# A change to a kernel

A Trainium2 kernel in raw Bass. Each change is traced through the code before it is run; then its result is given, and at the end why.

## The inputs

From the reference program:

~~~python
D_MODEL = 1024
BATCH = 1
SEQ = 512
DEPTH = 2
N_MIXERS = 2
CHUNK = 64
RMS_EPS = 1e-6
RWKV_HEAD = 64
RWKV_HEADS = D_MODEL // RWKV_HEAD
DECAY_LORA = max(32, int(round(1.8 * D_MODEL ** 0.5 / 32)) * 32)
A_LORA = max(32, int(round(1.8 * D_MODEL ** 0.5 / 32)) * 32)
GATE_LORA = max(32, int(round(0.6 * D_MODEL ** 0.8 / 32)) * 32)
GN_EPS = 64e-5
N_SHIFT_MIX = 6
SGU_BLOCK = 128
D_SGU = D_MODEL
SGU_GROUPS = 8
SGU_GROUP_DIM = D_SGU // SGU_GROUPS
LN_EPS = 1e-5
D_FF = -(-8 * D_MODEL // (3 * 256)) * 256
N_A = (DEPTH + 1) // N_MIXERS + (0 if N_MIXERS == 2 else 0)
N_B = DEPTH // N_MIXERS
DEPTH_2 = 1
D_MIX = D_MODEL
MLA_HEADS = 4
MLA_NOPE = 128
MLA_ROPE = 64
MLA_QK = MLA_NOPE + MLA_ROPE
MLA_V = 128
MLA_Q_LORA = 384
MLA_KV_LORA = 256
DIFF_HEADS = 4
DIFF_DQK = 64
DIFF_DV = 2 * DIFF_DQK
IN_MLA = MLA_Q_LORA + MLA_KV_LORA + MLA_ROPE
IN_DIFF_Q = DIFF_HEADS * 2 * DIFF_DQK
IN_DIFF_V = DIFF_HEADS * DIFF_DV
IN_COLS = IN_MLA + 2 * IN_DIFF_Q + IN_DIFF_V
def setup_inputs(seed=0):
    out = dict(first_inputs(seed))
    for name, value in second_inputs(seed + 1).items():
        if name != "x":
            out[name + "_2"] = value
    return out
def setup_inputs(seed=0):
    import zlib
    import numpy as np
    out = dict(_drawn_inputs(seed))
    spreads = {}
    factors = {'rwkv_w1': 2.992,
     'rwkv_w2': 2.965,
     'rwkv_gn_b': 2.947,
     'sgu_b_in': 4.106,
     'sgu_ln_b': 7.747,
     'ada_b_2': 8.0,
     'norm1_g_2': 8.0,
     'mla_q_lat_g_2': 8.0,
     'mla_w_q_up_2': 8.0,
     'mla_kv_lat_g_2': 8.0,
     'mla_w_kv_up_2': 5.291,
     'mla_q_g_2': 8.0,
     'mla_k_g_2': 8.0,
     'diff_q_g_2': 8.0,
     'diff_k_g_2': 8.0,
     'diff_lq1_2': 64.0,
     'diff_lk1_2': 64.0,
     'diff_lq2_2': 8.0,
     'diff_lk2_2': 8.0,
     'diff_subln_g_2': 8.0,
     'norm2_g_2': 8.0,
     'peer_w_q_2': 5.805,
     'peer_sub_keys_2': 5.794,
     'peer_u_2': 6.44,
     'peer_v_2': 5.791}
    for name, (base, spread) in spreads.items():
        noise = np.random.default_rng([zlib.crc32(name.encode()), seed]).standard_normal(out[name].shape)
        drawn = base * np.exp(spread * noise) if base else spread * noise
        out[name] = __import__('jax').numpy.asarray(drawn.astype(out[name].dtype))
    for name, factor in factors.items():
        out[name] = (out[name] * factor).astype(out[name].dtype)
    return out
~~~

## The kernel

This version passes the check below. Parts that the changes do not touch are left out, as marked.

~~~python
from contextlib import ExitStack
import numpy as np
import concourse.bass as bass
from concourse import mybir
F32 = mybir.dt.float32
R32 = mybir.dt.float32r
U8 = mybir.dt.uint8
U32 = mybir.dt.uint32
BF16 = mybir.dt.bfloat16
ALU = mybir.AluOpType
ACT = mybir.ActivationFunctionType
AX = mybir.AxisListType
T = 512
D = 1024
NT = T // 128
KD = D // 128
BASE = 16512
KB = 1024
AT_X, AT_RAW, AT_SPLIT, AT_PHASE, AT_CONST = 0, 16, 32, 56, 194
AHEAD = 2
E_HALF = float(np.exp(-0.5))
LEVELS = (1, 2, 4, 8, 16, 32, 64)
VEC1 = (("ng00", 8), ("ng02", 8), ("ng10", 8), ("ng12", 8), ("mix", 48), ("w0", 8), ("a0", 8), ("kk", 8),
        ("ka", 8), ("rk", 8))
VEC2 = (("bin", 8), ("adab", 48), ("n1", 8), ("n2", 8), ("qlat", 3), ("kvlat", 2), ("qg", 1), ("kg", 1),
        ("subln", 1), ("c", 8))
class Tok:
    def __init__(self, queue, at):
        self.queue, self.at = queue, at
class Landed:
    def __init__(self, sem, value):
        self.sem, self.value = sem, value
class DmaSem:
    def __init__(self, sem):
        self.sem, self.value = sem, 0
def flat(w):
    if w is None:
        return []
    if isinstance(w, (Tok, Landed)):
        return [w]
    return [y for x in w for y in flat(x)]
class Queue:
    def __init__(self, sem, chained=False):
        self.sem, self.items, self.named, self.chained = sem, [], set(), chained
    def __call__(self, fn, *args, w=None, **kw):
        waits = flat(w)
        if self.chained and self.items:
            waits.append(self.last())
        for t in waits:
            if isinstance(t, Tok):
                t.queue.named.add(t.at)
        tok = Tok(self, len(self.items))
        self.items.append((fn, args, kw, waits, None))
        return tok
    def dma(self, fn, out, in_, dsem, w=None):
        tok = self(fn, out, in_, w=w)
        self.items[-1] = self.items[-1][:4] + (dsem.sem,)
        dsem.value += 16
        return Landed(dsem.sem, dsem.value)
    def last(self):
        return Tok(self, len(self.items) - 1)
    def count(self):
        self.rank, n = {}, 0
        for i in sorted(self.named):
            n += 1
            self.rank[i] = n
    def flush(self, eng):
        seen = {}
        for i, (fn, args, kw, waits, dsem) in enumerate(self.items):
            need = {}
            for t in waits:
                sem, value = (t.queue.sem, t.queue.rank[t.at]) if isinstance(t, Tok) else (t.sem, t.value)
                if need.get(id(sem), (sem, 0))[1] < value:
                    need[id(sem)] = (sem, value)
            for k, (sem, value) in need.items():
                if seen.get(k, 0) < value:
                    eng.wait_ge(sem, value)
                    seen[k] = value
            ins = fn(*args, **kw)
            if dsem is not None:
                ins.then_inc(dsem, 16)
            elif i in self.named:
                ins.then_inc(self.sem, 1)
class Place:
    def __init__(self, ap, dsem=None):
        self.ap, self.free, self.dsem = ap, [], dsem
class Turns:
    def __init__(self, places):
        self.places, self.n = places, 0
    def get(self):
        p = self.places[self.n % len(self.places)]
        self.n += 1
        return p
def program(nc, I, out, ctx, first="rwkv", last="peer"):
    def sem(name):
        return ctx.enter_context(nc.semaphore(name))
    M, SP = Queue(sem("s_pe")), Queue(sem("s_sp"))
    S, V, G = (Queue(sem(n), chained=True) for n in ("s_act", "s_dve", "s_pool"))
    pe, act, dve, pool, sp = nc.tensor, nc.scalar, nc.vector, nc.gpsimd, nc.sync
    def place(name, kb, shape, dt=F32):
        return nc.alloc_sbuf_tensor_at(name, shape, dt, offset=BASE + kb * KB)
    X = place("x_rows", AT_X, [128, 4, D])[:, :, :]
    raws = Turns([Place(place(f"raw{i}", AT_RAW + 4 * i, [128, 1024])[:, :], DmaSem(sem(f"s_w{i}")))
                  for i in range(4)])
    splits = Turns([Place([place(f"w{n}{i}", AT_SPLIT + 8 * i + 4 * h, [128, 1024], R32)[:, :]
                           for h, n in enumerate("hl")]) for i in range(3)])
    views = {}
    def f(kb, cols):
        if (kb, cols) not in views:
            views[kb, cols] = place(f"f{kb}_{cols}", AT_PHASE + kb, [128, cols])
        return views[kb, cols][:, :]
    def fF(kb, k=8):
        return f(kb, k * 512).rearrange("p (k t) -> p k t", k=k)
    def fT(kb):
        return f(kb, 4 * D).rearrange("p (t d) -> p t d", t=4)
    def pair(name, kb, k):
        return [place(f"{name}_{n}", AT_PHASE + kb + 2 * k * h, [128, k, 512], R32)[:, :, :]
                for h, n in enumerate("hl")]
    psum = Turns([Place(ctx.enter_context(nc.psum_tensor(f"bank{i}", [128, 512], F32))[:, :]) for i in range(8)])
    at_c = [AT_CONST * KB]
    def sb(name, shape, dt=F32):
        size = int(np.prod(shape[1:])) * (1 if dt == U8 else 4)
        t = nc.alloc_sbuf_tensor_at(name, shape, dt, offset=BASE + at_c[0])
        at_c[0] += -(-size // 32) * 32
        return t
    ident = sb("ident", [128, 128])
    bones = sb("bones", [128, 128])
    vec1 = sb("vec1", [128, 128])
# ... lines 129 to 142 left out
    loads = {
        "ng00": I["norm_gains"][0, 0], "ng02": I["norm_gains"][0, 2], "ng10": I["norm_gains"][1, 0],
        "ng12": I["norm_gains"][1, 2], "w0": I["rwkv_w0"][0], "a0": I["rwkv_a0"][0],
        "mix": I["rwkv_mix"][0].rearrange("a d -> (a d)"),
        "kk": I["rwkv_k_k"][0], "ka": I["rwkv_k_a"][0], "rk": I["rwkv_r_k"][0].rearrange("h n -> (h n)"),
        "bin": I["sgu_b_in"][0, 0:D], "adab": I["ada_b_2"][0], "n1": I["norm1_g_2"][0], "n2": I["norm2_g_2"][0],
# ... lines 149 to 162 left out
    for v, dst in enumerate((vec1, vec2)):
# ... lines 164 to 166 left out
        b.free = [vec_ready]
    vec_ready = V(dve.tensor_copy, masks[:, :, :].rearrange("p a b -> p (a b)"), extra[:, 256:1536], w=c_all)
    extra_free = vec_ready
    def vec(name, k):
        v, at = stacks[name]
        return (vec1, vec2)[v][:, at + k:at + k + 1]
    def bcol(dst, vector, dsem, w):
        return SP.dma(sp.dma_start, dst, vector.partition_broadcast(128), dsem, w=w)
    turn = [0]
    def evac(out_, in_, w, scale=None):
        turn[0] += 1
        if turn[0] % 2:
            if scale is None:
                return S(act.copy, out_, in_, w=w)
            return S(act.activation, out_, in_, ACT.Copy, scale=scale, w=w)
        if scale is None:
            return V(dve.tensor_copy, out_, in_, w=w)
        return V(dve.tensor_scalar, out_, in_, scale, None, ALU.mult, w=w)
# ... lines 185 to 205 left out
        dst = slot.ap[0:rn, 0:kn * gw].rearrange("p (k n) -> p k n", k=kn)
# ... lines 207 to 215 left out
        slot.free = [th, tl]
        staged.append((hi, lo, [th, tl], two))
    def chunk(i):
        while len(staged) < min(i + 1 + AHEAD, len(chunks)):
            fetch()
        return staged[i]
    later = []
    def gemm(kind, operand, take, deps):
        rows, groups, split = plans[taken[0]]
        taken[0] += 1
# ... lines 226 to 259 left out
    def two_parts(src, parts, k, w, eng=None):
        th = S(act.copy, parts[0][:, k, :], src, w=w)
        return [th, V(dve.tensor_tensor, parts[1][:, k, :], src, parts[0][:, k, :].bitcast(F32), ALU.subtract,
                      w=[w, th])]
    def rows_of(n):
        return [(r, min(128, n - r)) for r in range(0, n, 128)]
    def rstd(cols, n, eps, w, view=None):
        c = small[:, cols] if view is None else view
        t = V(dve.tensor_scalar, c, c, 1.0 / n, eps, ALU.mult, ALU.add, w=w)
        t = S(act.sqrt, c, c, w=t)
        return V(dve.reciprocal, c, c, w=t)
    def rms_rows(src, n, junk, at, w):
        for tt in range(NT):
            t = S(act.activation, junk, src(tt), ACT.Square, accum_out=small[:, at + tt:at + tt + 1],
                  w=[w(tt) if callable(w) else w, ])
        return rstd(slice(at, at + NT), n, 1e-6, t)
    def to_fm(src, nft, dst, gain, w, take=None):
        out_ = []
        for ft in range(nft):
# ... lines 279 to 288 left out
        return out_
    def split_take(dst, gain, shift=None, tmp=None, w=None):
        tw = [Place(x) for x in tmp] if tmp else None
        def take(ft, b, t):
            g = gain(ft) if gain else 1.0
            if shift is None:
                th = S(act.activation, dst[0][:, ft, :], b, ACT.Copy, scale=g, w=[t, w])
                return [th, V(dve.scalar_tensor_tensor, dst[1][:, ft, :], b, g, dst[0][:, ft, :].bitcast(F32),
                              ALU.mult, ALU.subtract, w=[t, th])]
            p = tw[ft % 2]
            e = V(dve.tensor_scalar, p.ap, b, g, shift(ft), ALU.mult, ALU.add, w=[t, p.free])
            p.free = two_parts(p.ap, dst, ft, [e, w])
            split_take.done[ft] = p.free
            return e
        return take
    split_take.done = {}
    def norm_rows(x, tmp, w):
        r = rms_rows(lambda tt: x[:, tt, :], D, tmp[:, 0, :], 0, w)
        return [V(dve.tensor_scalar, tmp[:, tt, :], x[:, tt, :], small[:, tt:tt + 1], None, ALU.mult, w=r)
                for tt in range(NT)]
    def norm_fm(x, tmp, dst, gain, w, shift=None, temps=None):
        ts = norm_rows(x, tmp, w)
        take = split_take(dst, gain, shift, temps)
        got = to_fm(lambda tt, ft: tmp[:, tt, ft * 128:(ft + 1) * 128], KD, None, None, lambda tt: ts[tt], take)
        return [split_take.done[k] for k in range(KD)] if shift is not None else got
    gb = {"free0": None, "free1": None}
    def post_add(h, junk, h_done, gvec, x_w):
        gt = bcol(gb0[:, :], gvec, s_g0, gb["free0"])
        r = rms_rows(lambda tt: h[:, tt, :], D, junk, 0, h_done)
        ts = []
        for tt in range(NT):
            t = V(dve.scalar_tensor_tensor, h[:, tt, :], h[:, tt, :], small[:, tt:tt + 1], gb0[:, :],
                  ALU.mult, ALU.mult, w=[r, gt])
            ts.append(V(dve.tensor_tensor, X[:, tt, :], X[:, tt, :], h[:, tt, :], ALU.add, w=[t, x_w]))
        gb["free0"] = ts[-1]
        return ts
    def ffn_plan(i):
        for g0 in range(0, 2816, 512):
            for W in (I["ffn_w_gate"][i], I["ffn_w_up"][i]):
                plan(W, rows_of(D), g0, min(g0 + 512, 2816))
        plan(I["ffn_w_down"][i], rows_of(2816), 0, D)
    def ffn(i, x_done):
# ... lines 331 to 339 left out
        for g0 in range(0, nf * 128, 512):
            def gate(j, m, b, t, g0=g0):
                j += g0 // 128
                at[j] = p = tmp.get()
                ready[j] = S(act.activation, p.ap, b, ACT.Silu, w=[t, p.free])
                return ready[j]
            def up(j, m, b, t, g0=g0):
                j += g0 // 128
                p = at[j]
                e = V(dve.tensor_tensor, p.ap, p.ap, b, ALU.mult, w=[t, ready[j]])
                ready[j] = p.free = two_parts(p.ap, a2, j, e)
                return e
# ... lines 352 to 354 left out
        done = [[] for _ in range(NT)]
        last = [ready[j] for j in range(nf)]
        def take(tt, n0, n, b, t):
            e = evac(o[:, tt, n0:n0 + n], b, [t, last])
            done[tt].append(e)
            return e
        gemm("T", lambda k: (a2[0][:, k, :], a2[1][:, k, :]), take, lambda k: ready[k])
        return post_add(o, f(0, D), lambda tt: [done[tt], M.last()], I["norm_gains"][i, 3], x_done)
    def rwkv_plan():
        W = I["rwkv_w_rkv"][0]
        plan(W[1], rows_of(D), 0, D)
        plan(W[0], rows_of(D), 0, D)
        for n, width in (("w", 64), ("a", 64)):
            plan(I[f"rwkv_{n}1"][0], rows_of(D), 0, width)
            plan(I[f"rwkv_{n}2"][0], rows_of(width), 0, D, split=False)
        plan(I["rwkv_g1"][0], rows_of(D), 0, 160)
        plan(W[2], rows_of(D), 0, D)
        plan(I["rwkv_g2"][0], rows_of(160), 0, D, split=False)
        plan(I["rwkv_w_o"][0], rows_of(D), 0, D)
    def rwkv(x_done):
# ... lines 375 to 390 left out
        def mixed(i):
            ts = []
            for k in range(KD):
                p = mt.get()
                e = V(dve.scalar_tensor_tensor, p.ap, xx[:, k, :], vec("mix", i * 8 + k), h[:, k, :],
                      ALU.mult, ALU.add, w=[xd[k], p.free])
                e = two_parts(p.ap, xs, k, [e, xs_free[k]])
                p.free = e
                ts.append(e)
            return ts
        def xs_of(k):
            return xs[0][:, k, :], xs[1][:, k, :]
        def to(dst, toks, w=None):
            def take(j, m, b, t):
                toks[j] = evac(dst[:, j, :], b, [t, w])
                return toks[j]
            return take
        rt, kt, vt, wt, at, gt = {}, {}, {}, {}, {}, {}
        lo = [gb0[:, 0:512], gb0[:, 512:1024]]
        lof = [None]
        def project(i, take, kind="F"):
            ts = mixed(i)
            reads = gemm(kind, xs_of, take, lambda k: ts[k])
            for k in range(KD):
                xs_free[k] = [reads[k]]
        def lora(i, width, mid):
            mid_rows = gb1[:, 0:4 * width].rearrange("p (t n) -> p t n", t=4)
            got = {}
            def t1(tt, n0, n, b, t):
                got[tt] = S(act.copy, mid_rows[:, tt, :], b, w=[t, lof[0]])
                return got[tt]
# ... lines 422 to 431 left out
        def expand(width, md, take):
            rows = rows_of(width)
            gemm("F", lambda k: lo[k][0:rows[k][1], :], take, lambda k: md[k])
            lof[0] = [M.last()]
# ... lines 436 to 442 left out
        def keys(k):
            a = V(dve.tensor_scalar, ta[:, k, :], k_[:, k, :], vec("kk", k), None, ALU.mult, w=kt[k])
            c = S(act.activation, pt_[0], ta[:, k, :], ACT.Square, w=[a, tf[0]])
            b = psum.get()
            m = M(pe.matmul, b.ap, bones[:, :], pt_[0], start=True, stop=True, w=[c, b.free])
            c = S(act.sqrt, pt_[1], b.ap, w=m)
            b.free = [c]
            c = V(dve.tensor_scalar, pt_[1], pt_[1], 1e-12, None, ALU.max, w=c)
            c = V(dve.reciprocal, pt_[1], pt_[1], w=c)
            tf[0] = dn[k] = [m, V(dve.tensor_tensor, ta[:, k, :], ta[:, k, :], pt_[1], ALU.mult, w=c)]
# ... lines 453 to 493 left out
        def fin_w(j, m, b, t):
            e = S(act.activation, lw[:, j, :], b, ACT.Sigmoid, bias=vec("w0", j), w=t)
            wt[j] = V(dve.tensor_scalar, lw[:, j, :], lw[:, j, :], -E_HALF, None, ALU.mult, w=e)
            return e
        def fin_a(j, m, b, t):
            at[j] = S(act.activation, aa[:, j, :], b, ACT.Sigmoid, bias=vec("a0", j), w=[t, x_read])
            return at[j]
# ... lines 501 to 509 left out
        def take_v(tt, n0, n, b, t):
            vt[(tt, n0)] = evac(v_[:, tt, n0:n0 + n], b, [t, [dn[k] for k in range(KD)]])
            return vt[(tt, n0)]
# ... lines 513 to 523 left out
        def turn_bk(c):
            for src, dst, name in ((ba, bkT[c % 2][0], "b"), (ka, bkT[c % 2][1], "k")):
                for half in range(2):
                    b = psum.get()
                    for q in range(4):
                        t = M(pe.transpose, b.ap[:, q * 128:(q + 1) * 128],
                              src[:, half * 4 + q, c * 128:(c + 1) * 128], ident[:, :], w=[alld, b.free])
                    tr[name, c, half] = evac(dst[:, half * 512:(half + 1) * 512], b.ap, [t, bk_free[c % 2]])
                    b.free = [tr[name, c, half]]
        ST = f(128, 1024).rearrange("p (k v) -> p k v", k=8)
# ... lines 534 to 542 left out
        def mk(i):
            return masks[:, i, :].unsqueeze(1).to_broadcast([128, 4, 128])
        STRICT, INCL, M1T = 7, 8, 9
        idb = ident[:, :].unsqueeze(1).to_broadcast([128, 4, 128])
        free = [None, None]
# ... lines 548 to 550 left out
        for ch in range(4):
            cs = slice(ch * 128, (ch + 1) * 128)
            turn_bk(ch)
            for gp in range(2):
                pairs = range(4 * gp, 4 * gp + 4)
                have = [{}, {}]
                for q in range(2):
                    B = Tq[q]
# ... lines 559 to 571 left out
                for q in range(2):
                    B = Tq[q]
# ... lines 574 to 579 left out
                for li in range(1, len(LEVELS)):
                    for q in range(2):
                        B = Tq[q]
# ... lines 583 to 588 left out
                    for q in range(2):
                        B = Tq[q]
# ... lines 591 to 597 left out
                    for q in range(2):
                        B = Tq[q]
# ... lines 600 to 691 left out
        def take_g(ft, b, t):
            p = gy.get()
            e = V(dve.tensor_tensor, p.ap, b, gg[:, ft, :], ALU.mult, w=[t, gdone, p.free, gt[ft]])
            yd[ft] = p.free = two_parts(p.ap, yF, ft, [e, gdone])
            return e
# ... lines 697 to 699 left out
        def take_o(tt, n0, n, b, t):
            e = evac(o[:, tt, n0:n0 + n], b, [t, gdone])
            od[tt].append(e)
            return e
# ... lines 704 to 706 left out
    def sgu_plan():
        plan(I["sgu_w_in"][0], rows_of(D), D, 2 * D)
        plan(I["sgu_w_in"][0], rows_of(D), 0, D)
        plan(I["sgu_w_out"][0], rows_of(D), 0, D)
# ... lines 711 to 738 left out
        def take_u(j, m, b, t):
            ud[j] = S(act.activation, u[:, j, :], b, ACT.Gelu, bias=vec("bin", j), w=[t, start])
            return ud[j]
# ... lines 742 to 744 left out
        def take_v(tt, n0, n, b, t):
            p = btmp.get()
            e = V(dve.tensor_tensor, p.ap, b, bb0[:, n0 - D:n0 - D + n], ALU.add, w=[t, bl, p.free, start])
            vd[tt, n0 - D] = S(act.activation, v[:, tt, n0 - D:n0 - D + n], p.ap, ACT.Gelu, w=[e, start])
            p.free = [vd[tt, n0 - D]]
            return e
# ... lines 751 to 769 left out
        us = []
# ... lines 771 to 782 left out
        def take_o(tt, n0, n, b, t):
            e = evac(o[:, tt, n0:n0 + n], b, t)
            od[tt].append(e)
            return e
# ... lines 787 to 789 left out
    def ada_plan():
        for g in range(12):
            plan(I["ada_w_2"][0], rows_of(D), g * 512, g * 512 + 512, split=False)
    def ada():
# ... lines 794 to 813 left out
        b.free = [e]
# ... lines 815 to 818 left out
        return V(dve.scalar_tensor_tensor, small[:, 312:320], mod[:, 32:40], 1.0, vec2[:, a2:a2 + 8], ALU.add,
                 ALU.mult, w=e), x
    def gate_rows(dst, col, w):
        out_ = []
        for hf in range(2):
            b = psum.get()
            for i in range(4):
                k = hf * 4 + i
                t = M(pe.matmul, b.ap[:, i * 128:(i + 1) * 128], mod[:, col + k:col + k + 1].to_broadcast([128, 128]),
                      ident[:, :], start=True, stop=True, w=[w, b.free])
            e = V(dve.tensor_copy, dst[:, hf * 512:(hf + 1) * 512], b.ap, w=t)
            b.free = [e]
            out_.append(e)
        return out_
    def attn_plan():
        plan(I["w_in_2"][0], rows_of(D), 0, 2240)
        plan(I["mla_w_q_up_2"][0], rows_of(384), 0, 768)
        plan(I["mla_w_kv_up_2"][0], rows_of(256), 0, 1024)
        plan(I["w_out_2"][0], rows_of(D), 0, D)
    def attn(x_done, md):
        hF = pair("attnh", 0, 8)
# ... lines 840 to 845 left out
        def take_p(tt, n0, n, b, t):
            e = evac(pj[:, tt, n0:n0 + n], b, [t, start])
            pd[tt].append(e)
            return e
# ... lines 850 to 860 left out
        for dst, src in ((gq, I["diff_q_g_2"][0]), (gk, I["diff_k_g_2"][0]), (gm, I["mla_q_g_2"][0, 128:192]),
                         (gmk, I["mla_k_g_2"][0, 128:192]), (lam[:, 0:64], I["diff_lq1_2"][0]),
                         (lam[:, 64:128], I["diff_lk1_2"][0]), (lam[:, 128:192], I["diff_lq2_2"][0]),
                         (lam[:, 192:256], I["diff_lk2_2"][0])):
            ml = SP.dma(sp.dma_start, dst, src.partition_broadcast(128), s_m, w=start)
        e = V(dve.tensor_tensor, lam[:, 0:64], lam[:, 0:64], lam[:, 64:128], ALU.mult, w=ml)
        e2 = V(dve.tensor_tensor, lam[:, 128:192], lam[:, 128:192], lam[:, 192:256], ALU.mult, w=ml)
        e = V(dve.reduce_sum, ls[:, 0:1], lam[:, 0:64], AX.X, w=e)
        e2 = V(dve.reduce_sum, ls[:, 1:2], lam[:, 128:192], AX.X, w=e2)
# ... lines 870 to 880 left out
        e2 = rstd(None, 256, 1e-6, e2, view=rs[:, :, 1])
# ... lines 882 to 895 left out
        def take_q(tt, n0, n, b, t):
            e = evac(qt_[:, tt, n0:n0 + n], b, [t, start])
            td[tt].append(e)
            return e
        def take_kv(tt, n0, n, b, t):
            e = evac(kv[:, tt, n0:n0 + n], b, [t, start])
            td[tt].append(e)
            return e
# ... lines 904 to 927 left out
            def bc(v_, n, m):
                return v_.unsqueeze(2).to_broadcast([128, n, m])
# ... lines 930 to 1058 left out
        fence = [M.last(), md_]
# ... lines 1060 to 1066 left out
        def take_x(tt, n0, n, b, t):
            e = V(dve.tensor_tensor, tmp[:, tt, n0:n0 + n], b, gb0[:, n0:n0 + n], ALU.mult, w=[t, g1, fence])
            xn[tt].append(V(dve.tensor_tensor, X[:, tt, n0:n0 + n], X[:, tt, n0:n0 + n], tmp[:, tt, n0:n0 + n],
                            ALU.add, w=[e, x_done]))
            return e
# ... lines 1072 to 1074 left out
    def peer_plan():
        plan(I["peer_w_q_2"][0], rows_of(D), 0, 2048)
    def peer(x_done, md):
        hF = pair("peerh", 0, 8)
# ... lines 1079 to 1087 left out
        for g in range(4):
            b = psum.get()
            for i in range(4):
                t = M(pe.transpose, b.ap[:, i * 128:(i + 1) * 128], kn_[:, g * 4 + i, :], ident[:, :],
                      w=[kl, b.free])
            e = evac(kT[:, g * 4:g * 4 + 4, :], b.ap.rearrange("p (a b) -> p a b", a=4), t)
# ... lines 1094 to 1096 left out
        def take_q(j, m, b, t):
            qd[j] = evac(qF[:, j, :], b, [t, start])
            return qd[j]
        gemm("F", lambda k: (hF[0][:, k, :], hF[1][:, k, :]), take_q, lambda k: hd[k])
        A5 = f(80, 4096)
        sc = A5[:, 0:2048].rearrange("p (s n) -> p s n", s=16)
        o = [2048]
        def take(n):
            o[0] += n
            return A5[:, o[0] - n:o[0]]
# ... lines 1107 to 1118 left out
        trs = [gb0[:, 144 + i * 128:272 + i * 128] for i in range(3)]
        it = SP.dma(sp.dma_start, gb0[:, 0:128], I["k_iota"].partition_broadcast(128), s_g0, w=[gb["free0"], start])
        stage = [f(96 + 16 * i, 4096).rearrange("p (j t) -> p j t", j=128) for i in range(2)]
        s_st = [DmaSem(sem(f"s_st{i}")) for i in range(2)]
        stf = [start, start]
        Gd = nc.dram_tensor("coefs", [16, 128, 128 * 32], F32, kind="Internal").ap()
        oh = Turns([Place((f(128 + i, 128), f(128 + i, 256)[:, 128:256])) for i in range(8)])
        for p in oh.places:
            p.free = flat(start)
        prev = None
        prev_t = None
        written = []
        for tt in range(NT):
            sd = []
            for g in range(4):
                b = psum.get()
                for i in range(4):
                    s = g * 4 + i
                    t = M(pe.matmul, b.ap[:, i * 128:(i + 1) * 128], qF[:, s, tt * 128:(tt + 1) * 128], kT[:, s, :],
                          start=True, stop=True, w=[qd[s], kd, b.free])
                e = S(act.copy, sc[:, g * 4:g * 4 + 4, :], b.ap.rearrange("p (a b) -> p a b", a=4),
                      w=[t, prev, start])
                b.free = [e]
# ... lines 1142 to 1146 left out
                i0, i1 = si[:, s * 16:s * 16 + 8].bitcast(U32), si[:, s * 16 + 8:s * 16 + 16].bitcast(U32)
                a = V(dve.max, m0, sc[:, s, :], w=w0)
                a2 = V(dve.max_index, i0, m0, sc[:, s, :], w=a)
                a = V(dve.match_replace, sc[:, s, :], m0, sc[:, s, :], -3.0e38, w=a2)
                a = V(dve.max, m1, sc[:, s, :], w=a)
                ms.append(V(dve.max_index, i1, m1, sc[:, s, :], w=a))
            a = V(dve.tensor_copy, sif, si.bitcast(U32), w=ms[-1])
            s4 = sv.rearrange("p (h s n) -> p h s n", h=8, s=2)
            f4 = sif.rearrange("p (h s n) -> p h s n", h=8, s=2)
            fr = []
            for h in range(8):
                ch = cand[:, h * 256:(h + 1) * 256]
                c3 = ch.rearrange("p (a b) -> p a b", a=16)
# ... lines 1160 to 1162 left out
                i0, i1 = fp[:, h * 16:h * 16 + 8].bitcast(U32), fp[:, h * 16 + 8:h * 16 + 16].bitcast(U32)
                b_ = V(dve.max, m0, ch, w=b_)
                b_ = V(dve.max_index, i0, m0, ch, w=b_)
                b_ = V(dve.match_replace, ch, m0, ch, -3.0e38, w=b_)
                b_ = V(dve.max, m1, ch, w=b_)
                fr.append(V(dve.max_index, i1, m1, ch, w=b_))
            fpu = fp.bitcast(U32)
            au, bu = fa.bitcast(U32), fb.bitcast(U32)
            x1 = V(dve.tensor_single_scalar, au, fpu, 4, ALU.logical_shift_right, w=fr[-1])
            x2 = V(dve.tensor_single_scalar, bu, fpu, 15, ALU.bitwise_and, w=fr[-1])
            x1 = V(dve.tensor_copy, fa, au, w=x1)
            x2 = V(dve.tensor_copy, fb, bu, w=x2)
            c4 = cand.rearrange("p (h k a) -> p h k a", h=8, k=16)
            e = fr[-1]
            for src, half, dst, xw in ((fa, 0, ii, x1), (fb, 1, jj, x2)):
                s3 = src.rearrange("p (h k) -> p h k", h=8)
                for h in range(8):
                    c3 = cand[:, h * 256:(h + 1) * 256].rearrange("p (k a) -> p k a", k=16)
                    e1 = V(dve.tensor_tensor, c3, s3[:, h, :].unsqueeze(2).to_broadcast([128, 16, 16]),
                           iob.unsqueeze(1).to_broadcast([128, 16, 16]), ALU.is_equal, w=[e, xw, it])
                    e1 = V(dve.tensor_tensor, c3, c3, f4[:, h, half, :].unsqueeze(1).to_broadcast([128, 16, 16]),
                           ALU.mult, w=[e1, a])
                e = V(dve.tensor_reduce, dst, cand.rearrange("p (k a) -> p k a", a=16), AX.X, ALU.add, w=e1)
            ije = e
            fv3 = fv.rearrange("p (h k) -> p h k", h=8)
            sw3 = sw.rearrange("p (h k) -> p h k", h=8)
            g3 = gt_.rearrange("p (h k) -> p h k", h=8)
            y = V(dve.tensor_tensor, sw3, fv3, fv3[:, :, 0:1].to_broadcast([128, 8, 16]), ALU.subtract,
                  w=[fr[-1], prev])
            y = S(act.activation, sw, sw, ACT.Exp, w=y)
# ... lines 1193 to 1195 left out
            b = psum.get()
            for i, src in enumerate((ii, jj, gt_)):
                t = M(pe.transpose, b.ap[:, i * 128:(i + 1) * 128], src, ident[:, :], w=[ije, y, b.free])
            te = V(dve.tensor_copy, gb0[:, 144:528], b.ap[:, 0:384], w=[t, prev_t, it])
            b.free = [te]
            prev = [t, y, te]
            for part in range(4):
                sp_ = part % 2
                for q in range(0, 32, 4):
                    b = psum.get()
                    for x in range(4):
                        c = part * 32 + q + x
                        p = oh.get()
                        oi, oj = p.ap
                        on, eng = (G, pool) if c % 4 == 0 else (V, dve)
                        a1 = on(eng.tensor_scalar, oi, iot, trs[0][:, c:c + 1], 0.0, ALU.is_equal, ALU.add,
                                w=[te, it, p.free])
                        a2 = V(dve.tensor_scalar, oj, iot, trs[1][:, c:c + 1], trs[2][:, c:c + 1], ALU.is_equal,
                               ALU.mult, w=[te, it, p.free])
                        t = M(pe.matmul, b.ap[:, x * 128:(x + 1) * 128], oi, oj, start=True, stop=True,
                              w=[a1, a2, b.free])
                        p.free = [t]
                    e = S(act.copy, stage[sp_][:, :, q:q + 4].rearrange("p j t -> p t j"),
                          b.ap.rearrange("p (t j) -> p t j", t=4), w=[t, stf[sp_]])
                    b.free = [e]
                prev_t = [a1, a2, G.last()]
                wd = SP.dma(sp.dma_start, Gd[tt * 4 + part], stage[sp_].rearrange("p j t -> p (j t)"), s_st[sp_], w=e)
                stf[sp_] = [wd]
                written.append(wd)
        fence = [written, M.last(), V.last(), S.last(), G.last(), start]
        NG = 64
        def slots(kb, n, name, cols):
            return Turns([Place(f(kb + q * cols // 256, cols), DmaSem(sem(f"{name}{q}"))) for q in range(n)])
        Ub, Vb, Gb = slots(48, 3, "s_u", 1024), slots(60, 3, "s_v", 1024), slots(72, 2, "s_gd", 2048)
        gl = Turns([Place(f(88 + 2 * q, 512)) for q in range(2)])
        Cb = Turns([Place([place(f"coef{n}{q}", AT_PHASE + 92 + 8 * q + 4 * h, [128, 1024], R32)[:, :]
                           for h, n in enumerate("hl")]) for q in range(2)])
        Tb = Turns([Place([place(f"ut{n}{q}", AT_PHASE + 108 + 8 * q + 4 * h, [128, 1024], R32)[:, :]
                           for h, n in enumerate("hl")]) for q in range(2)])
        Vs = Turns([Place([place(f"vs{n}{q}", AT_RAW + 8 * q + 4 * h, [128, 1024], R32)[:, :]
                           for h, n in enumerate("hl")]) for q in range(5)])
        for r in (Ub, Vb, Gb, Tb, Cb, Vs, gl):
            for p in r.places:
                p.free = flat(fence)
        Y = fT(32)
        z = [G(pool.memset, Y[:, tt, :], 0.0, w=fence) for tt in range(NT)]
        yt = {(tt, n): z[tt] for tt in range(NT) for n in range(2)}
        Ud = I["peer_u_2"][0].rearrange("(i j) d -> i j d", j=128)
        Vd = I["peer_v_2"][0].rearrange("(i j) d -> i j d", j=128)
        pend = None
        def outputs(c, vs, cd):
            for n in range(2):
                for tt in range(NT):
                    b = psum.get()
                    for x in range(2):
                        v, vw = vs[x]
                        for i, (cp, vp) in enumerate(((0, 0), (0, 1), (1, 0))):
                            t = M(pe.matmul, b.ap, c.ap[cp][:, x * 512 + tt * 128:x * 512 + (tt + 1) * 128],
                                  v.ap[vp][:, n * 512:(n + 1) * 512], start=x == 0 and i == 0,
                                  stop=x == 1 and i == 2, w=[b.free, vw, cd[x]])
                    e = V(dve.tensor_tensor, Y[:, tt, n * 512:(n + 1) * 512], Y[:, tt, n * 512:(n + 1) * 512], b.ap,
                          ALU.add, w=[t, yt[tt, n]])
                    yt[tt, n] = e
                    b.free = [e]
            c.free = vs[0][0].free = vs[1][0].free = [t]
        def loads(g):
            if g % 2 == 0:
                gd_ = Gb.get()
                loads.gd = gd_, SP.dma(sp.dma_start, gd_.ap.rearrange("p (h x) -> p h x", h=16),
                                       Gd.rearrange("h i x -> i h x")[:, :, 64 * g:64 * g + 128], gd_.dsem,
                                       w=gd_.free)
            us, vs = [], []
            for x in range(2):
                u = Ub.get()
                us.append((u, SP.dma(sp.dma_start, u.ap, Ud[:, 2 * g + x, :], u.dsem, w=u.free)))
                v = Vb.get()
                vl = SP.dma(sp.dma_start, v.ap, Vd[:, 2 * g + x, :], v.dsem, w=v.free)
                p = Vs.get()
                t1 = G(pool.tensor_copy, p.ap[0], v.ap, w=[vl, p.free])
                t2 = G(pool.tensor_tensor, p.ap[1], v.ap, p.ap[0].bitcast(F32), ALU.subtract, w=[vl, t1, p.free])
                v.free = [t1, t2]
                vs.append((p, [t1, t2]))
            return us, vs
        for g in range(NG):
            us, vs = loads(g)
            gd_, gld = loads.gd
            c = Cb.get()
            g4 = gd_.ap.rearrange("p (h j t) -> p j h t", h=16, j=4)
            cd, tts = [], []
            for x in range(2):
                tb = Tb.get()
                u, ul = us[x]
                es = []
                for hf in range(2):
                    b = psum.get()
                    hs = slice(hf * 512, (hf + 1) * 512)
                    for i in range(4):
                        k = hf * 4 + i
                        t = M(pe.transpose, b.ap[:, i * 128:(i + 1) * 128], u.ap[:, k * 128:(k + 1) * 128],
                              ident[:, :], w=[ul, b.free])
                    e = S(act.copy, tb.ap[0][:, hs], b.ap, w=[t, tb.free])
                    e2 = V(dve.tensor_tensor, tb.ap[1][:, hs], b.ap, tb.ap[0][:, hs].bitcast(F32), ALU.subtract,
                           w=[t, e, tb.free])
                    b.free = [e, e2]
                    es.append([e, e2])
                u.free = [t]
                tts.append((tb, es))
            for x in range(2):
                tb, es = tts[x]
                b = psum.get()
                for k in range(KD):
                    for i, (up, hp) in enumerate(((0, 0), (0, 1), (1, 0))):
                        t = M(pe.matmul, b.ap, tb.ap[up][:, k * 128:(k + 1) * 128], hF[hp][:, k, :],
                              start=k == 0 and i == 0, stop=k == 7 and i == 2, w=[es[k // 4], b.free])
                tb.free = [t]
                gp_ = gl.get()
                e = S(act.activation, gp_.ap, b.ap, ACT.Gelu, w=[t, gp_.free])
                b.free = [e]
                e = V(dve.tensor_tensor, gp_.ap.rearrange("p (h t) -> p h t", h=16),
                      gp_.ap.rearrange("p (h t) -> p h t", h=16), g4[:, 2 * (g % 2) + x], ALU.mult, w=[e, gld])
                gd_.free = [e]
                xs_ = slice(x * 512, (x + 1) * 512)
                e1 = S(act.copy, c.ap[0][:, xs_], gp_.ap, w=[e, c.free])
                e2 = V(dve.tensor_tensor, c.ap[1][:, xs_], gp_.ap, c.ap[0][:, xs_].bitcast(F32), ALU.subtract,
                       w=[e1, e, c.free])
                gp_.free = [e1, e2]
                cd.append([e1, e2])
            if pend is not None:
                outputs(*pend)
            pend = (c, vs, cd)
        outputs(*pend)
        for tt in range(NT):
            a = V(dve.tensor_tensor, Y[:, tt, :], Y[:, tt, :], gb1[:, :], ALU.mult, w=[yt[tt, 0], yt[tt, 1], g2])
            a = V(dve.tensor_tensor, X[:, tt, :], X[:, tt, :], Y[:, tt, :], ALU.add, w=a)
            fins.append(a)
        return fins[-4:]
    fins = []
    stages = ["rwkv", "ffn0", "sgu", "ffn1", "attn", "peer"]
    run = stages[stages.index(first):stages.index(last) + 1]
    xd = SP.dma(sp.dma_start, X, I["x"][0].rearrange("(t p) d -> p t d", p=128), s_x)
    xd = [xd, vec_ready]
    for s in run:
        if s == "attn" or (s == "peer" and "attn" not in run):
            ada_plan()
        if s[:3] == "ffn":
            ffn_plan(int(s[3]))
        else:
            {"rwkv": rwkv_plan, "sgu": sgu_plan, "attn": attn_plan, "peer": peer_plan}[s]()
    md = None
    for s in run:
        if s in ("attn", "peer") and md is None:
            md = ada()
        if s == "rwkv":
# ... lines 1349 to 1353 left out
        elif s == "peer":
            xd = peer(xd, md)
        else:
            xd = ffn(int(s[3]), xd)
    od = SP.dma(sp.dma_start, out[0].rearrange("(t p) d -> p t d", p=128), X, s_o, w=xd)
    SP(sp.nop, w=od)
    for q in (M, S, V, G, SP):
        q.count()
    block = ctx.enter_context(nc.Block())
    @block.tensor
    def _(eng):
        M.flush(eng)
    @block.scalar
    def _(eng):
        S.flush(eng)
    @block.vector
    def _(eng):
        V.flush(eng)
    @block.gpsimd
    def _(eng):
        G.flush(eng)
    @block.sync
    def _(eng):
        SP.flush(eng)
# ... lines 1378 to 1397 left out
def kernel(**inputs):
# ... lines 1399 to 1402 left out
    for name, a in list(inputs.items()) + list(constants().items()):
        a = np.ascontiguousarray(a)
        arrays[f"in_{name}"] = a
        aps[name] = nc.dram_tensor(f"in_{name}", a.shape, mybir.dt.from_np(a.dtype), kind="ExternalInput").ap()
    out = nc.dram_tensor("out_0", (1, T, D), F32, kind="ExternalOutput").ap()
# ... lines 1408 to 1412 left out
~~~

## The check

Each version is built for the chip and then run in the instruction-level simulator with its race detector on. The run must end, and the outputs must be finite and agree with the reference within bounds. A version can fail by a data race, a semaphore race, a deadlock, NaN or inf, wrong values, a read of memory that it has not written, or a refusal by the build. The simulator fills memory that was never written with NaN and refuses most reads of bytes that still belong to an earlier tile. The race detector takes semaphore waits and drains, with what follows from them, as order. Queue order serves between TensorE's matmuls and transposes, except in the row-tile case below; on another engine it does not order a compute instruction's write after an earlier compute instruction's read, whatever the distance. It also counts as data races, when nothing orders them, two engines on one PSUM bank and 32-partition quadrant, reads included; two matmuls from different row tiles of one tiling mode into one bank and quadrant; and two Pool instructions in which different Q7 cores both read or both write the same 16 partitions, the cores being counted from each operand's start partition. A wait on an engine's compute instruction covers its earlier compute instructions. Most reads of SBUF or PSUM bytes last written under another tensor's name are refused, padding included.

## Change 1, to the kernel above

~~~diff
--- before.py
+++ after.py
@@ -18,6 +18,7 @@
 KB = 1024
 AT_X, AT_RAW, AT_SPLIT, AT_PHASE, AT_CONST = 0, 16, 32, 56, 194
 AHEAD = 2
+NEARLY = 96
 E_HALF = float(np.exp(-0.5))
 LEVELS = (1, 2, 4, 8, 16, 32, 64)
 VEC1 = (("ng00", 8), ("ng02", 8), ("ng10", 8), ("ng12", 8), ("mix", 48), ("w0", 8), ("a0", 8), ("kk", 8),
@@ -41,24 +42,27 @@
     return [y for x in w for y in flat(x)]
 class Queue:
     def __init__(self, sem, chained=False):
-        self.sem, self.items, self.named, self.chained = sem, [], set(), chained
+        self.sem, self.items, self.named, self.chained, self.done = sem, [], set(), chained, None
     def __call__(self, fn, *args, w=None, **kw):
         waits = flat(w)
-        if self.chained and self.items:
-            waits.append(self.last())
+        if self.chained and self.done is not None:
+            waits.append(self.done)
         for t in waits:
             if isinstance(t, Tok):
                 t.queue.named.add(t.at)
-        tok = Tok(self, len(self.items))
+        before = self.done
+        self.done = tok = Tok(self, len(self.items))
         self.items.append((fn, args, kw, waits, None))
+        self.before = before
         return tok
     def dma(self, fn, out, in_, dsem, w=None):
-        tok = self(fn, out, in_, w=w)
+        self(fn, out, in_, w=w)
         self.items[-1] = self.items[-1][:4] + (dsem.sem,)
+        self.done = self.before
         dsem.value += 16
         return Landed(dsem.sem, dsem.value)
     def last(self):
-        return Tok(self, len(self.items) - 1)
+        return self.done
     def count(self):
         self.rank, n = {}, 0
         for i in sorted(self.named):
@@ -83,13 +87,21 @@
                 ins.then_inc(self.sem, 1)
 class Place:
     def __init__(self, ap, dsem=None):
-        self.ap, self.free, self.dsem = ap, [], dsem
+        self.ap, self.dsem, self.busy, self.last = ap, dsem, False, []
+    @property
+    def free(self):
+        return self.last
+    @free.setter
+    def free(self, toks):
+        self.last, self.busy = toks, False
 class Turns:
     def __init__(self, places):
         self.places, self.n = places, 0
     def get(self):
         p = self.places[self.n % len(self.places)]
         self.n += 1
+        assert not p.busy
+        p.busy = True
         return p
 def program(nc, I, out, ctx, first="rwkv", last="peer"):
     def sem(name):
@@ -1125,6 +1137,70 @@
         oh = Turns([Place((f(128 + i, 128), f(128 + i, 256)[:, 128:256])) for i in range(8)])
         for p in oh.places:
             p.free = flat(start)
+        Ud = I["peer_u_2"][0].rearrange("(i j) d -> i j d", j=128)
+        Vd = I["peer_v_2"][0].rearrange("(i j) d -> i j d", j=128)
+        Ad = nc.dram_tensor("acts", [NEARLY, 128, T], F32, kind="Internal").ap()
+        ring_free = [M.last(), S.last(), V.last()]
+        Eu = Turns([Place(place(f"eu{q}", AT_RAW + 4 * q, [128, 1024])[:, :], DmaSem(sem(f"s_eu{q}")))
+                    for q in range(3)])
+        Et = Turns([Place([place(f"et{n}{q}", AT_RAW + 12 + 8 * q + 4 * h, [128, 1024], R32)[:, :]
+                           for h, n in enumerate("hl")]) for q in range(2)])
+        Eg = Turns([Place(place(f"eg{q}", AT_RAW + 28 + 2 * q, [128, 512])[:, :], DmaSem(sem(f"s_eg{q}")))
+                    for q in range(4)])
+        for r in (Eu, Et, Eg):
+            for p in r.places:
+                p.free = ring_free
+        awritten = []
+        def turn_rows(u, ul, tb):
+            es = []
+            for hf in range(2):
+                b = psum.get()
+                hs = slice(hf * 512, (hf + 1) * 512)
+                for i in range(4):
+                    k = hf * 4 + i
+                    t = M(pe.transpose, b.ap[:, i * 128:(i + 1) * 128], u.ap[:, k * 128:(k + 1) * 128],
+                          ident[:, :], w=[ul, b.free])
+                e = S(act.copy, tb.ap[0][:, hs], b.ap, w=[t, tb.free])
+                e2 = V(dve.tensor_tensor, tb.ap[1][:, hs], b.ap, tb.ap[0][:, hs].bitcast(F32), ALU.subtract,
+                       w=[t, e, tb.free])
+                b.free = [e, e2]
+                es.append([e, e2])
+            u.free = [t]
+            return es
+        def activate(tb, es, dst, w):
+            b = psum.get()
+            for k in range(KD):
+                for i, (up, hp) in enumerate(((0, 0), (0, 1), (1, 0))):
+                    t = M(pe.matmul, b.ap, tb.ap[up][:, k * 128:(k + 1) * 128], hF[hp][:, k, :],
+                          start=k == 0 and i == 0, stop=k == 7 and i == 2, w=[es[k // 4], b.free])
+            tb.free = [t]
+            e = S(act.activation, dst, b.ap, ACT.Gelu, w=[t, w])
+            b.free = [e]
+            return e
+        early = {}
+        def early_load(j):
+            u = Eu.get()
+            early[j] = [u, SP.dma(sp.dma_start, u.ap, Ud[:, j, :], u.dsem, w=u.free)]
+        def early_turn(j):
+            tb = Et.get()
+            early[j] = [tb, turn_rows(*early[j], tb)]
+        def early_unit(j):
+            if j + 2 < NEARLY:
+                early_load(j + 2)
+            if j + 1 < NEARLY:
+                early_turn(j + 1)
+            g = Eg.get()
+            e = activate(*early.pop(j), g.ap, g.free)
+            g.free = [G.dma(pool.dma_start, Ad[j], g.ap, g.dsem, w=e)]
+            awritten.append(g.free)
+        early_load(0)
+        early_load(1)
+        early_turn(0)
+        ahead = [lambda j=j: early_unit(j) for j in range(NEARLY)]
+        def between(n=1):
+            for _ in range(n):
+                if ahead:
+                    ahead.pop(0)()
         prev = None
         prev_t = None
         written = []
@@ -1150,6 +1226,8 @@
                 a = V(dve.match_replace, sc[:, s, :], m0, sc[:, s, :], -3.0e38, w=a2)
                 a = V(dve.max, m1, sc[:, s, :], w=a)
                 ms.append(V(dve.max_index, i1, m1, sc[:, s, :], w=a))
+                if s % 2:
+                    between()
             a = V(dve.tensor_copy, sif, si.bitcast(U32), w=ms[-1])
             s4 = sv.rearrange("p (h s n) -> p h s n", h=8, s=2)
             f4 = sif.rearrange("p (h s n) -> p h s n", h=8, s=2)
@@ -1166,6 +1244,7 @@
                 b_ = V(dve.match_replace, ch, m0, ch, -3.0e38, w=b_)
                 b_ = V(dve.max, m1, ch, w=b_)
                 fr.append(V(dve.max_index, i1, m1, ch, w=b_))
+                between()
             fpu = fp.bitcast(U32)
             au, bu = fa.bitcast(U32), fb.bitcast(U32)
             x1 = V(dve.tensor_single_scalar, au, fpu, 4, ALU.logical_shift_right, w=fr[-1])
@@ -1182,6 +1261,8 @@
                            iob.unsqueeze(1).to_broadcast([128, 16, 16]), ALU.is_equal, w=[e, xw, it])
                     e1 = V(dve.tensor_tensor, c3, c3, f4[:, h, half, :].unsqueeze(1).to_broadcast([128, 16, 16]),
                            ALU.mult, w=[e1, a])
+                    if h % 2:
+                        between()
                 e = V(dve.tensor_reduce, dst, cand.rearrange("p (k a) -> p k a", a=16), AX.X, ALU.add, w=e1)
             ije = e
             fv3 = fv.rearrange("p (h k) -> p h k", h=8)
@@ -1218,16 +1299,19 @@
                     e = S(act.copy, stage[sp_][:, :, q:q + 4].rearrange("p j t -> p t j"),
                           b.ap.rearrange("p (t j) -> p t j", t=4), w=[t, stf[sp_]])
                     b.free = [e]
+                    if q % 16 == 12:
+                        between()
                 prev_t = [a1, a2, G.last()]
                 wd = SP.dma(sp.dma_start, Gd[tt * 4 + part], stage[sp_].rearrange("p j t -> p (j t)"), s_st[sp_], w=e)
                 stf[sp_] = [wd]
                 written.append(wd)
-        fence = [written, M.last(), V.last(), S.last(), G.last(), start]
+        between(NEARLY)
+        fence = [written, awritten, M.last(), V.last(), S.last(), G.last(), start]
         NG = 64
         def slots(kb, n, name, cols):
             return Turns([Place(f(kb + q * cols // 256, cols), DmaSem(sem(f"{name}{q}"))) for q in range(n)])
         Ub, Vb, Gb = slots(48, 3, "s_u", 1024), slots(60, 3, "s_v", 1024), slots(72, 2, "s_gd", 2048)
-        gl = Turns([Place(f(88 + 2 * q, 512)) for q in range(2)])
+        gl = slots(124, 6, "s_gl", 512)
         Cb = Turns([Place([place(f"coef{n}{q}", AT_PHASE + 92 + 8 * q + 4 * h, [128, 1024], R32)[:, :]
                            for h, n in enumerate("hl")]) for q in range(2)])
         Tb = Turns([Place([place(f"ut{n}{q}", AT_PHASE + 108 + 8 * q + 4 * h, [128, 1024], R32)[:, :]
@@ -1240,8 +1324,6 @@
         Y = fT(32)
         z = [G(pool.memset, Y[:, tt, :], 0.0, w=fence) for tt in range(NT)]
         yt = {(tt, n): z[tt] for tt in range(NT) for n in range(2)}
-        Ud = I["peer_u_2"][0].rearrange("(i j) d -> i j d", j=128)
-        Vd = I["peer_v_2"][0].rearrange("(i j) d -> i j d", j=128)
         pend = None
         def outputs(c, vs, cd):
             for n in range(2):
@@ -1266,54 +1348,41 @@
                                        w=gd_.free)
             us, vs = [], []
             for x in range(2):
-                u = Ub.get()
-                us.append((u, SP.dma(sp.dma_start, u.ap, Ud[:, 2 * g + x, :], u.dsem, w=u.free)))
+                if 2 * g < NEARLY:
+                    u = gl.get()
+                    us.append((u, SP.dma(sp.dma_start, u.ap, Ad[2 * g + x], u.dsem, w=u.free)))
+                else:
+                    u = Ub.get()
+                    us.append((u, SP.dma(sp.dma_start, u.ap, Ud[:, 2 * g + x, :], u.dsem, w=u.free)))
                 v = Vb.get()
                 vl = SP.dma(sp.dma_start, v.ap, Vd[:, 2 * g + x, :], v.dsem, w=v.free)
                 p = Vs.get()
-                t1 = G(pool.tensor_copy, p.ap[0], v.ap, w=[vl, p.free])
+                t1 = S(act.copy, p.ap[0], v.ap, w=[vl, p.free])
                 t2 = G(pool.tensor_tensor, p.ap[1], v.ap, p.ap[0].bitcast(F32), ALU.subtract, w=[vl, t1, p.free])
                 v.free = [t1, t2]
                 vs.append((p, [t1, t2]))
             return us, vs
+        nxt = loads(0)
         for g in range(NG):
-            us, vs = loads(g)
-            gd_, gld = loads.gd
+            (us, vs), (gd_, gld) = nxt, loads.gd
             c = Cb.get()
             g4 = gd_.ap.rearrange("p (h j t) -> p j h t", h=16, j=4)
             cd, tts = [], []
+            whole = 2 * g >= NEARLY
+            if whole:
+                for x in range(2):
+                    tb = Tb.get()
+                    tts.append((tb, turn_rows(*us[x], tb)))
             for x in range(2):
-                tb = Tb.get()
-                u, ul = us[x]
-                es = []
-                for hf in range(2):
-                    b = psum.get()
-                    hs = slice(hf * 512, (hf + 1) * 512)
-                    for i in range(4):
-                        k = hf * 4 + i
-                        t = M(pe.transpose, b.ap[:, i * 128:(i + 1) * 128], u.ap[:, k * 128:(k + 1) * 128],
-                              ident[:, :], w=[ul, b.free])
-                    e = S(act.copy, tb.ap[0][:, hs], b.ap, w=[t, tb.free])
-                    e2 = V(dve.tensor_tensor, tb.ap[1][:, hs], b.ap, tb.ap[0][:, hs].bitcast(F32), ALU.subtract,
-                           w=[t, e, tb.free])
-                    b.free = [e, e2]
-                    es.append([e, e2])
-                u.free = [t]
-                tts.append((tb, es))
-            for x in range(2):
-                tb, es = tts[x]
-                b = psum.get()
-                for k in range(KD):
-                    for i, (up, hp) in enumerate(((0, 0), (0, 1), (1, 0))):
-                        t = M(pe.matmul, b.ap, tb.ap[up][:, k * 128:(k + 1) * 128], hF[hp][:, k, :],
-                              start=k == 0 and i == 0, stop=k == 7 and i == 2, w=[es[k // 4], b.free])
-                tb.free = [t]
-                gp_ = gl.get()
-                e = S(act.activation, gp_.ap, b.ap, ACT.Gelu, w=[t, gp_.free])
-                b.free = [e]
+                if whole:
+                    gp_ = gl.get()
+                    e = activate(*tts[x], gp_.ap, gp_.free)
+                else:
+                    gp_, e = us[x]
                 e = V(dve.tensor_tensor, gp_.ap.rearrange("p (h t) -> p h t", h=16),
                       gp_.ap.rearrange("p (h t) -> p h t", h=16), g4[:, 2 * (g % 2) + x], ALU.mult, w=[e, gld])
-                gd_.free = [e]
+                if g % 2:
+                    gd_.free = [e]
                 xs_ = slice(x * 512, (x + 1) * 512)
                 e1 = S(act.copy, c.ap[0][:, xs_], gp_.ap, w=[e, c.free])
                 e2 = V(dve.tensor_tensor, c.ap[1][:, xs_], gp_.ap, c.ap[0][:, xs_].bitcast(F32), ALU.subtract,
@@ -1323,6 +1392,8 @@
             if pend is not None:
                 outputs(*pend)
             pend = (c, vs, cd)
+            if g + 1 < NG:
+                nxt = loads(g + 1)
         outputs(*pend)
         for tt in range(NT):
             a = V(dve.tensor_tensor, Y[:, tt, :], Y[:, tt, :], gb1[:, :], ALU.mult, w=[yt[tt, 0], yt[tt, 1], g2])
~~~

### Trace

1. The hunks, in order.
- `NEARLY = 96`.
- `Queue` gains `done` and `before`. The chain and `last()` now use `done`, and `dma` restores `done` to its earlier value.
- `Place.free` becomes a property whose setter clears `busy`. `Turns.get` asserts `not p.busy`.
- `peer` gains a DRAM tensor `Ad` [96,128,512] and rings `Eu` (3), `Et` (2), `Eg` (4) in the AT_RAW area with semaphores `s_eu*`, `s_eg*`. It also gains `turn_rows`, `activate`, `early_unit` and `between`.
- Calls to `between()` are placed in the tt loop.
- `between(NEARLY)` follows the loop, and `fence` gains `awritten`.
- `gl` becomes six slots at kb 124 with semaphores `s_gl*`.
- `loads` fetches `Ad` for g < 48. The `t1` copy moves from Pool to ScalarE.
- `loads(g+1)` is issued at the end of trip g. `gd_.free` is set on odd g only.

2. Queue bookkeeping: can a token name a DMA item, whose `flush` branch increments only `dsem`? For `G.dma`, `__call__` adds a wait on the old `done`, sets `done` to the new token and keeps the old one in `before`. `dma` then puts `self.done = self.before`. The returned `Landed` carries `dsem`. The next Pool item therefore waits on the last compute item, so no rank is allotted to an item that never increments `s_pool`. For the first item of a queue, `done` is None and the guard skips it. `M` is not chained, and `M.last()` is its newest token. `flat(None)` gives an empty list.

3. Space for the early rings, relative to AT_RAW: Eu 0..12 KB; Et 12+8q+4h, so 12..28; Eg 28+2q, so 28..36. In absolute kb this is 16..52, below AT_PHASE at 56. It lies over `raws` (16..32) and `splits` (32..56). Are those still in use? `peer` is the last stage, and its only plan is `peer_w_q_2`, consumed by the `gemm` before the rings. The inner lines of `fetch` and `gemm` are left out. The printed `slot.free = [th, tl]`, together with `staged` carrying those tokens for the matmuls, puts raw readers before the matmuls. `ring_free = [M.last(), S.last(), V.last()]` then covers the matmuls and both splitting engines. The first DMA into each Eu slot, the first copies into each Et and the first Gelu into each Eg all wait on it.

4. Early unit by hand. Before the loop: loads 0 and 1 take Eu0 and Eu1; turn 0 takes Et0 and frees Eu0.
- Unit 0: load 2 takes Eu2, turn 1 takes Et1 and frees Eu1, activate 0 frees Et0, Eg0 goes to `Ad[0]`.
- Unit 1: load 3 takes Eu0 (freed), turn 2 takes Et0 (freed by activate 0).
- Unit 50: load 52 takes Eu1, freed by turn 49; turn 51 takes Et1, freed by activate 49; Eg2 was freed at unit 46.
- Unit 95: no load and no turn; `early.pop(95)` holds Et1.

No assertion fires. `early[j]` is [u, landed] before the turn and [tb, es] after it, which matches `turn_rows(u, ul, tb)` and `activate(tb, es, ...)`.

5. Hazards in the unit. Eu is overwritten after `u.free = [t]`, the last transpose; TensorE matmuls complete in order. Et is overwritten after `tb.free = [t]`; those matmuls waited on `es`, both S and V, so V's read of `tb.ap[0]` is behind them. Eg is overwritten by S only after the `Landed` of its own DMA, with `w=g.free`. Each Eg slot has its own semaphore and at most one DMA in flight, as the Trainium skill's DMA page asks; the last value is 24·16 = 384.

6. PSUM. `turn_rows` has S read the bank, then V read it with `w=[t, e, ...]`, so the two never meet. `b.free = [e, e2]` holds the next TensorE write. Is a bank still held when `between()` is called? In the part loop it follows `b.free = [e]`; at the s and h calls the printed code holds none. Each unit takes and frees three banks. V's subtract has one PSUM tensor input, which is allowed.

7. Does `between()` disturb the surrounding code's variables? Everything inside it is local to functions, and the lambda binds `j=j`. Calls per tt: 8 + 8 + 8 + 8 = 32, so 96 units finish in three trips, and later calls find `ahead` empty. `G.last()` in `prev_t` is the last Pool compute item, not the DMA, and it still covers the reads of `trs`.

8. hF at phase kb 0..32 is read by the early matmuls. The `gemm` of `take_q` read it after `hd[k]` on the same TensorE queue, and the old final loop read it after the tt loop. Printed tt buffers (80..96, 96..128, 128..136) avoid it; the left-out placements are not guessed at.

9. `Ad` through DRAM: SP reads `Ad[2g+x]` in `loads`. Who orders that after the Pool DMAs? `awritten` collects every `g.free`, `fence` contains it, and gl is still in the `for r in (...)` list, so the first use of every gl slot waits on it. SP also waits on the fence for Gb first. The shapes [128,512] agree.

10. gl space: 124 + 2·5 + 2 = 136, so absolute 180..192, under AT_CONST 194. Tb ends at 108 + 16 = 124. The bytes last belonged to `oh`, whose readers are under `M.last()` in the fence, and each slot is fully written by DMA or Gelu before it is read. The new semaphores number 13.

11. Final loop turns.
- Trip 0 has gl 0,1 and Vs 0,1; at its end loads(1) takes gl 2,3 and Vs 2,3.
- Trip 1: outputs(0) frees Vs 0,1 and Cb0; loads(2) takes Vs 4,0 and Gb1.
- Trip 3 ends with loads(4), taking Gb0, freed at g = 1.
- Trip 47: loads(48) takes Ub 0,1. Trip 48 turns both, frees them, and takes two gl slots; loads(49) takes Ub 2,0.
- Trip 63 issues no load.

`loads.gd` is read at the start of the trip, after the matching call, so an even g sees its new slot and an odd g keeps it.

12. Is `gd_.free` set only on odd g enough? Its readers are all on V, which is chained, so the last one covers the other three.

13. `t1` on S: the copy overwrites `p.ap[0]`, which Pool read in an older `t2`. `p.free = [t]` is a matmul that waited on `vw = [t1, t2]`, so the read is ordered. `v.free = [t1, t2]` guards the next V load. The gl reload waits for S's `e1` and V's `e2`. An fp32 SBUF source with an R32 output is the operand form `two_parts` produces on ScalarE.

14. Deadlock: every wait names an item appended earlier in one program order, and each queue issues in that order, so no cycle can form. Could the assertion refuse an older user? Printed ones such as `mt`, `gy`, `btmp`, `oh` and `psum` assign `free` after `get`. Left-out users cannot be checked; a ring reused before its release would already have been unguarded.

15. Weighing: no fault was found. The riskiest new access is the SP read of `Ad` written by Pool DMAs, closed by `fence = [written, awritten, ...]`; next is the reuse of AT_RAW, closed by `ring_free`. What remains is the `busy` assertion against left-out lines. The forecast is that the version will pass.

Verdict before the run: it passes the check (chance of passing: 88 in 100).

### Result

The version passed the check.

## Why change 1 passed

A near version deadlocked:

~~~text
DeadlockException: Deadlock detected!
simulate(): machine quiescent with 5 timeline(s) still parked — deadlock:
  Core 0: PL waits for an instruction of its own.
  Core 0: PL is stuck at I-38091 (DMACopy, kernel.py:80): s_pool (Sem104) is 52 and must be >= 53. PL I-38162 (TensorScalarPtr, kernel.py:80) would add 1, but comes 47 instructions after this wait, on the same engine; 259 more instructions would add to it.
  Core 0: PE is stuck at I-10670 (EventSemaphore, just before kernel.py:80): s_act (Sem102) is 1077 and must be >= 1079. ACT I-23625 (Activation, kernel.py:80) would add 1, but comes 1 instruction after I-23624, where ACT is stuck; 764 more instructions would add to it.
[cut]
~~~

From that version to this one:

~~~diff
--- before.py
+++ after.py
@@ -43,22 +43,25 @@
 class Queue:
     def __init__(self, sem, chained=False):
-        self.sem, self.items, self.named, self.chained = sem, [], set(), chained
+        self.sem, self.items, self.named, self.chained, self.done = sem, [], set(), chained, None
     def __call__(self, fn, *args, w=None, **kw):
         waits = flat(w)
-        if self.chained and self.items:
-            waits.append(self.last())
+        if self.chained and self.done is not None:
+            waits.append(self.done)
         for t in waits:
             if isinstance(t, Tok):
                 t.queue.named.add(t.at)
-        tok = Tok(self, len(self.items))
+        before = self.done
+        self.done = tok = Tok(self, len(self.items))
         self.items.append((fn, args, kw, waits, None))
+        self.before = before
         return tok
     def dma(self, fn, out, in_, dsem, w=None):
-        tok = self(fn, out, in_, w=w)
+        self(fn, out, in_, w=w)
         self.items[-1] = self.items[-1][:4] + (dsem.sem,)
+        self.done = self.before
         dsem.value += 16
         return Landed(dsem.sem, dsem.value)
     def last(self):
-        return Tok(self, len(self.items) - 1)
+        return self.done
     def count(self):
         self.rank, n = {}, 0
~~~

The easiest place to break is the new `g.free = [G.dma(pool.dma_start, Ad[j], g.ap, g.dsem, w=e)]`, which puts DMAs on a chained queue. In `flush`, an item with a `dsem` takes `ins.then_inc(dsem, 16)`, and the `elif i in self.named` branch that increments the queue's own semaphore is skipped. A token naming a DMA is therefore given a rank that no increment pays for.

The near version did this. `waits.append(self.last())` with `return Tok(self, len(self.items) - 1)` made the item after a DMA wait on that DMA. Its message fits: the Pool DMACopy I-38091 needs `s_pool` at 53 while it stands at 52, and the next instruction that adds comes later on the same engine. The DMA before it is likely the unpaid item. The TensorE wait on `s_act` is likely a consequence, since ScalarE was parked too.

Here `self.done = self.before` in `dma` leaves `done` at the last compute item, and both the chain and `last()` use it. Every named item then increments its queue's semaphore. DMA completion stays ordered separately: the `Landed` token guards reuse of the Eg slot through `g.free`, and `awritten` in `fence` holds the later reads of `Ad`. The rule comes from the code; the message confirms it. On a chip: not run.

The trace in hindsight. Step 2 decided it: it traced `self.done = self.before` and showed that no rank falls on a DMA.
Step 6, "Each unit takes and frees three banks": unit 95 has no turn and takes one.
Step 10, "The bytes last belonged to `oh`, whose readers are under `M.last()`": `oh` covers 128..136 only. 124..128 belonged to `stage[1]` (112..128), whose DMA readers are covered by `written` in the fence.
Step 14, from waits naming earlier items, "so no cycle can form": that property also holds in the near version, which deadlocked; a named item must also increment.
Steps 3, 8 and 14 rested partly on left-out lines. The pass settles for the simulator the `busy` assertion and the left-out placements. Step 15 ranked the `Ad` read riskiest, not the queue bookkeeping.

To carry over. When a DMA is put on a queue whose items wait on their predecessor, check that every item a wait can name increments the semaphore that the wait counts, and that the DMA's own completion is waited on separately wherever its buffer is reused or its result read.
